# A change to a kernel

A Trainium2 kernel in Tile. Each change is traced through the code before it is run; then its result is given, and at the end why.

## The inputs

From the reference program:

~~~python
D_MODEL = 1024
BATCH = 1
SEQ = 512
DEPTH = 1
BLOCK = 128
EPS = 1e-6
MLA_HEADS = 8
MLA_NOPE = 64
MLA_ROPE = 32
MLA_V = 64
MLA_KV_RANK = 256
ROPE_THETA = 10000.0
DIL_PATTERNS = ((128, 1), (512, 4), (2048, 16))
N_DIL_GROUPS = 3
DIL_HEADS = 8
DIL_HEAD_DIM = 64
N_EXPERT_GROUPS = 4
EXPERTS_PER_GROUP = 8
N_EXPERTS = N_EXPERT_GROUPS * EXPERTS_PER_GROUP
TOP_K_EXPERT = 2
D_FF_EXPERT = 256
MLA_Q_COLS = MLA_HEADS * (MLA_NOPE + MLA_ROPE)
DIL_COLS = 3 * N_DIL_GROUPS * DIL_HEADS * DIL_HEAD_DIM
GATE_COLS = 2 * D_MODEL
IN_COLS = MLA_Q_COLS + MLA_KV_RANK + MLA_ROPE + DIL_COLS + GATE_COLS
DEPTH_2 = 2
HEAD_DIM = 64
MOBA_HEADS = 8
SB_HEADS = 8
MOBA_WIDTH = MOBA_HEADS * HEAD_DIM
SB_WIDTH = SB_HEADS * HEAD_DIM
ATTN_IN = 3 * (MOBA_WIDTH + SB_WIDTH)
ATTN_OUT = MOBA_WIDTH + SB_WIDTH
MOBA_BLOCK = 256
MOBA_TOPK = 3
MOBA_Q_CHUNK = 32
SB_Q_BLOCK = 128
ROPE_THETA_2 = 500000.0
ROPE_DIMS = HEAD_DIM // 4
GDN_HEADS = 8
GDN_HEAD_DIM = 128
GDN_CONV = 4
def setup_inputs(seed=0):
    out = dict(first_inputs(seed))
    for name, value in second_inputs(seed + 1).items():
        if name != "x":
            out[name + "_2"] = value
    return out
def setup_inputs(seed=0):
    import zlib
    import numpy as np
    out = dict(_drawn_inputs(seed))
    spreads = {}
    factors = {'norm_attn': 4.388,
     'b_gate': 8.0,
     'norm_ckv': 5.895,
     'q_norm_mla': 8.0,
     'k_norm_mla': 8.0,
     'q_norm_dil': 8.0,
     'k_norm_dil': 5.146,
     'b_router_group': 59.16,
     'b_router_expert': 21.522,
     'norm_mix_g_2': 3.19,
     'norm_ffn_g_2': 13.592,
     'gdn_norm_g_2': 26.694,
     'norm_ffn': 5.57}
    for name, (base, spread) in spreads.items():
        noise = np.random.default_rng([zlib.crc32(name.encode()), seed]).standard_normal(out[name].shape)
        drawn = base * np.exp(spread * noise) if base else spread * noise
        out[name] = jnp.asarray(drawn.astype(out[name].dtype))
    for name, factor in factors.items():
        out[name] = (out[name] * factor).astype(out[name].dtype)
    return out
~~~

## The kernel

This version passes the check below. Parts that the changes do not touch are left out, as marked.

~~~python
import math
from contextlib import ExitStack
from itertools import zip_longest
import numpy as np
import concourse.bass as bass
import concourse.tile as tile
from concourse import mybir
F32 = mybir.dt.float32
F32R = mybir.dt.float32r
BF = mybir.dt.bfloat16
I32 = mybir.dt.int32
AF = mybir.ActivationFunctionType
OP = mybir.AluOpType
# ... lines 14 to 18 left out
NT = 4
D = 1024
KD = 8
def shape_constants():
# ... lines 23 to 46 left out
    at = {}
# ... lines 48 to 55 left out
class Model:
    def __init__(self, tc, I, out):
        self.tc, self.nc, self.I, self.out = tc, tc.nc, I, out
        self.slots = 64
# ... lines 60 to 71 left out
    def ps(self, tag, name=None, bufs=None, dt=F32, shape=(128, 512)):
        return self.psum.tile(list(shape), dt, name=name or tag, tag=tag,
                              bufs=bufs or {"acc": 3, "s": 2, "t": 2, "o": 1}[tag])
# ... lines 75 to 80 left out
        raw = cut(self.wraw.tile([128, 1024], F32, name="wraw"))
# ... lines 82 to 107 left out
    def proj_tok(self, w, c0, ncols, nk, lhs, consume, tail=3, keep=0):
# ... lines 109 to 117 left out
            accs = {t: self.ps("acc" if t < 3 else "s", name=f"acc{t}") for t in range(NT)}
# ... lines 119 to 125 left out
                accs[t] = self.ps("acc", name="acc")
# ... lines 127 to 146 left out
    def rsqrt_mean(self, pool, ss, n, width, name):
        nc = self.nc
        ms = pool.tile([128, width], F32, name=name + "m")
        rs = pool.tile([128, width], F32, name=name + "r")
# ... lines 151 to 153 left out
    def norm_tile(self, pool, h, src, grow):
# ... lines 155 to 157 left out
        rs = self.rsqrt_mean(pool, ss, D, 1, "nt_")
        nc.vector.scalar_tensor_tensor(h, src, rs[:, :1], grow, op0=OP.mult, op1=OP.mult)
        return rs
    def norm_T(self, pool, t, src, A, B, dst, bufs=2):
# ... lines 162 to 167 left out
        rs = self.rsqrt_mean(self.small, ss, D, 1, "nt_")
# ... lines 169 to 214 left out
        nc.scalar.activation(c, r, AF.Sin, scale=-1.0, bias=self.halfpi[:, :1])
        return s, c
    def run(self, at):
        tc, nc, I = self.tc, self.nc, self.I
        self.at = at
        with ExitStack() as ctx:
            E = self.E = ctx.enter_context
            cp = self.cp = E(tc.tile_pool(name="const", bufs=1))
            self.wraw = E(tc.tile_pool(name="wraw", bufs=3))
            self.whl = E(tc.tile_pool(name="whl", bufs=4))
            self.small = E(tc.tile_pool(name="small", bufs=2))
# ... lines 226 to 229 left out
            self.hp = self.hctx.enter_context(tc.tile_pool(name="hT", bufs=1))
# ... lines 231 to 244 left out
            self.one = cp.tile([128, 1], F32, name="one")
# ... lines 246 to 306 left out
    def first_mix(self):
        tc, nc, I = self.tc, self.nc, self.I
# ... lines 309 to 312 left out
        right = dict(side="right", reuse_waits="tile")
        lhs = lambda k, t: (hh[:, k, t * 128:(t + 1) * 128], hl[:, k, t * 128:(t + 1) * 128])
        rhs = lambda k: (hh[:, k], hl[:, k])
        with ExitStack() as ctx:
            E = ctx.enter_context
            kp = E(tc.tile_pool(name="keep", bufs=1, **right))
            oA = (kp.tile([128, 4, T], F32R, name="oAh"), kp.tile([128, 4, T], F32R, name="oAl"))
            with tc.tile_pool(name="nrm", bufs=2, **right) as np_:
# ... lines 321 to 329 left out
            dp = left.enter_context(tc.tile_pool(name="dil", bufs=2, reuse_waits="tile"))
            dil = Dilated(self, ap, dp, w_in, H)
            with tc.tile_pool(name="soft", bufs=1, reuse_waits="tile") as sp:
# ... lines 333 to 336 left out
            with tc.tile_pool(name="dilq", bufs=1, **right) as qp:
# ... lines 338 to 356 left out
                    ps = self.ps("acc", name="gps")
# ... lines 358 to 365 left out
            with tc.tile_pool(name="dilr", bufs=1, **right) as rp:
                dil.combine(rp, oB)
            X = self.new_x()
# ... lines 369 to 371 left out
            mp = E(tc.tile_pool(name="merge", bufs=2, **right))
            M = self.new_h()
# ... lines 374 to 391 left out
        r = self.wraw.tile([128, 1024], F32, name="wraw")[:n, :128]
# ... lines 393 to 402 left out
        nc, I = self.nc, self.I
        m = self.wraw.tile([128, 1024], F32, name="wraw")[:, :I["masks"].shape[1]]
# ... lines 405 to 424 left out
        nc, I = self.nc, self.I
# ... lines 426 to 428 left out
            raw = self.wraw.tile([128, 1024], F32, name="wraw")
# ... lines 430 to 440 left out
                nc.tensor.matmul(p[32 * g:32 * g + 32, :256], self.cst("ones")[:, :32],
                                 self.acc_ada[:, g * 256:(g + 1) * 256], start=True, stop=True)
# ... lines 443 to 466 left out
    def ada_norm(self, pool, l, part, t, bufs=2):
# ... lines 468 to 471 left out
    def add_out(self, pool, w, nk, lhs, gate, after):
        nc, X = self.nc, self.X
        for c in range(2):
            sl = slice(c * 512, c * 512 + 512)
            def consume(t, ps):
# ... lines 477 to 482 left out
    def second_mix(self):
        tc, nc, I, X = self.tc, self.nc, self.I, self.X
        right = dict(side="right", reuse_waits="tile")
        w_in = I["attn_w_in_2"][0]
        with tc.tile_pool(name="nrm2", bufs=2, **right) as np_:
# ... lines 488 to 492 left out
        with ExitStack() as ctx:
            E = ctx.enter_context
# ... lines 495 to 503 left out
            mp = mctx.enter_context(tc.tile_pool(name="moba", bufs=1, **right))
            wp = mctx.enter_context(tc.tile_pool(name="mobaw", bufs=2, **right))
# ... lines 506 to 521 left out
            def roped(a, evict):
                def consume(t, ps):
# ... lines 524 to 548 left out
            def v_proj(a):
                V = self.new_v(ap)
                def consume(t, ps):
# ... lines 552 to 554 left out
            V = v_proj(2)
# ... lines 556 to 569 left out
                    ps = self.ps("acc", name="sps")
# ... lines 571 to 582 left out
            V = v_proj(5)
# ... lines 584 to 609 left out
            tp = E(tc.tile_pool(name="attn", bufs=2, reuse_waits="tile"))
# ... lines 611 to 617 left out
    def stick_pair(self, ap, sp, q, k, V, p, oB):
        nc = self.nc
        banks = [[(0, 0)], [(1, 0)], [(0, 1), (0, 3)], [(1, 1), (1, 3)], [(0, 2), (1, 2)]]
        Z, at = [], {}
        for b, jobs in enumerate(banks):
            z = self.ps(("acc", "s", "acc", "s", "acc")[b], name="Z")
# ... lines 624 to 658 left out
        for b, jobs in enumerate(banks):
            for s, j in jobs:
                _, o, n = at[s, j]
# ... lines 662 to 676 left out
    def ffn(self, l, after):
        tc, nc, I = self.tc, self.nc, self.I
        right = dict(side="right", reuse_waits="tile")
# ... lines 680 to 683 left out
        with tc.tile_pool(name="hid", bufs=1, **right) as hp, tc.tile_pool(name="hidw", bufs=2, **right) as wp:
# ... lines 685 to 687 left out
            for f in range(NF):
# ... lines 689 to 695 left out
                for j in range(2):
# ... lines 697 to 702 left out
                    self.proj_feat(u, KD, rhs, p)
                    ps.append(p)
                s = wp.tile([128, T], F32, name="ao")
# ... lines 706 to 709 left out
            self.add_out(wp, I["ffn_w_out_2"][l], NF,
# ... lines 711 to 713 left out
    def gdn(self):
        tc, nc, I = self.tc, self.nc, self.I
        right = dict(side="right", reuse_waits="tile")
# ... lines 717 to 719 left out
        NH, C = 8, 128
        xd = self.dram.tile([128, NT, D], F32, name="xd")
        nc.sync.dma_start(xd, self.X)
        self.xctx.close()
        rowd = self.dram.tile([2, NH, T], F32, name="rowd")
        with ExitStack() as ctx:
            E = ctx.enter_context
            mp = E(tc.tile_pool(name="gmain", bufs=1, **right))
            tile_ = lambda nm: mp.tile([128, NH, T], F32, name=nm)
            K, Q, V, X = (tile_(n) for n in ("gk", "gq", "gv", "gx"))
            sp = E(tc.tile_pool(name="gsmall", bufs=1, **right))
            lp = E(tc.tile_pool(name="glev", bufs=1, **right))
# ... lines 732 to 746 left out
            raw = self.wraw.tile([128, 1024], F32, name="wraw")[:, :128].rearrange("p (k n) -> p k n", k=KD)
            nc.sync.dma_start(raw, w_in[:, 4096:4112].rearrange("(k p) n -> p k n", p=128))
            uh = self.whl.tile([128, 1024], F32R, name="whi")[:, :128].rearrange("p (k n) -> p k n", k=KD)
            ul = self.whl.tile([128, 1024], F32R, name="wlo")[:, :128].rearrange("p (k n) -> p k n", k=KD)
# ... lines 751 to 753 left out
            for h in range(3):
                u = self.unit(w_in[:, (8 + h) * 128:(9 + h) * 128].rearrange("(k p) n -> p k n", p=128), KD, 128)
                first.append((u, self.ps("acc", name="gps")))
            self.feat_start(first + [((uh, ul), gab[:16])], KD, rhs)
# ... lines 758 to 764 left out
            def decay():
# ... lines 766 to 771 left out
                nc.vector.tensor_tensor(xs[:, :, :8], pv[:, :, :8], dtb[:, None, :].to_broadcast([128, NT, 8]), op=OP.add)
                nc.vector.tensor_scalar(xs[:, :, 8:], pv[:, :, 8:], -1.0, None, op0=OP.mult)
                nc.scalar.activation(sf, xs, AF.Abs)
                nc.scalar.activation(sf, sf, AF.Exp, scale=-1.0)
                nc.scalar.activation(sf, sf, AF.Ln, bias=self.one[:, :1])
                nc.vector.scalar_tensor_tensor(sf, xs, 0.0, sf, op0=OP.max, op1=OP.add)
                nc.scalar.activation(beta, lbeta, AF.Exp, scale=-1.0)
                g = small("gg")
                nc.vector.scalar_tensor_tensor(g, sf[:, :, :8], -1.0, ea[:, None, :].to_broadcast([128, NT, 8]),
# ... lines 781 to 783 left out
                nc.tensor.matmul(ps[:, 32:64], self.cst("ones"), flat(g), start=True, stop=True)
# ... lines 785 to 795 left out
            def proj(f, consume):
                if f in first:
                    return consume(first[f])
                u = self.unit(w_in[:, f * 128:(f + 1) * 128].rearrange("(k p) n -> p k n", p=128), KD, 128)
                ps = self.ps("acc", name="gps")
                self.proj_feat(u, KD, rhs, ps)
                consume(ps)
            def conved(f, dst):
                def consume(ps):
                    y = cw.tile([128, T], F32, name="gy")
                    w = lambda i: conv[:, i * 24 + f:i * 24 + f + 1]
                    nc.scalar.activation(y, ps, AF.Copy, scale=w(3))
# ... lines 808 to 811 left out
                proj(f, consume)
            def with_norms(f0, dst, extra, between=None):
                SS = self.ps("o", name="gss")
                sqs = []
                for h in range(NH):
# ... lines 817 to 819 left out
                    sqs.append(sq)
# ... lines 821 to 841 left out
            def expo(e, col):
                self.masked = nc.gpsimd.tensor_tensor(e, e, mask[:, None, :].to_broadcast([128, 4, C]), op=OP.add)
# ... lines 844 to 883 left out
            def substitute(count):
                for j in steps[:count]:
                    n = 32 - j
                    tv = V[:, 4, j % 2 * 256:][:, :j * n].rearrange("p (i m) -> p i m", i=j)
                    nc.vector.tensor_tensor(tv, U[:, :j, j:j + 1].to_broadcast([128, j, n]),
                                            W[:, j:j + 1, j:].to_broadcast([128, j, n]), op=OP.mult)
                    nc.vector.tensor_tensor(W[:, :j, j:], W[:, :j, j:], tv, op=OP.subtract)
                del steps[:count]
            Xv = X.rearrange("p h (n c) -> p h n c", n=NT)
            with tc.issue_after(self.masked.ins):
                nc.gpsimd.memset(X, 0.0)
# ... lines 895 to 904 left out
            def between(h):
# ... lines 906 to 908 left out
                elif h < 6:
# ... lines 910 to 924 left out
            def merge(h):
# ... lines 926 to 933 left out
                nc.scalar.activation(u, v4(p), AF.Copy)
# ... lines 935 to 947 left out
                nc.scalar.activation(u[hi, :, lo], p[hi, :, lo], AF.Copy)
# ... lines 949 to 953 left out
            def merges(*heads):
                for _ in zip_longest(*(merge(h) for h in heads)):
# ... lines 956 to 958 left out
            for i, h in enumerate(order):
# ... lines 960 to 964 left out
                nc.scalar.activation(V[:, h], p, AF.Copy)
# ... lines 966 to 972 left out
            Z = BT
            def gate(h):
                def consume(ps):
# ... lines 976 to 978 left out
                proj(24 + h, consume)
            rp = E(tc.tile_pool(name="grec", bufs=2, **right))
            S = E(tc.tile_pool(name="gS", bufs=1, **right)).tile([128, NH, C], F32, name="gS")
            h4 = lambda p: p.rearrange("p (h c) -> p h c", h=4)
            def chunk(n, h0):
                ch = slice(n * C, (n + 1) * C)
                hs = range(h0, h0 + 4)
                e = rp.tile([128, 4, C], F32, name="gea2")
                nc.gpsimd.dma_start(e, drow(1, h0, n * C, [[T, 4], [1, C]]))
                expo(e, lambda i: col[:, n, h0 + i:h0 + i + 1])
                KQ = self.ps("acc", name="gKQ")
                for i, h in enumerate(hs):
                    nc.tensor.matmul(h4(KQ)[:, i], K[:, h, ch], Q[:, h, ch], start=True, stop=True)
                at = rp.tile([128, 4, C], F32, name="gat")
                nc.vector.tensor_tensor(at, h4(KQ), e, op=OP.mult)
                if n:
                    KS = self.ps("s", name="gKS")
                    r = rp.tile([128, 4, C], F32, name="gr")
# ... lines 997 to 1004 left out
                vn = rp.tile([128, 4, C], F32, name="gvn")
                nc.vector.tensor_tensor(vn, h4(VN), beta[:, n, h0:h0 + 4, None].to_broadcast([128, 4, C]), op=OP.mult)
                if n < NT - 1:
# ... lines 1008 to 1010 left out
                    kt = rp.tile([128, 4, C], F32, name="gkt")
                    nc.vector.tensor_tensor(kt, h4(p), kd[:, n, h0:h0 + 4, None].to_broadcast([128, 4, C]), op=OP.mult)
# ... lines 1013 to 1017 left out
                if n:
                    for i, h in enumerate(hs):
                        nc.scalar.activation(o[:, i], h4(QS)[:, i], AF.Copy, scale=eq[:, n, h:h + 1])
                if n < NT - 1:
                    SU = self.ps("acc", name="gSU")
# ... lines 1023 to 1030 left out
                AV = self.ps("acc", name="gAV")
                for i, h in enumerate(hs):
                    nc.tensor.matmul(h4(AV)[:, i], at[:, i], vn[:, i], start=True, stop=True)
                if n:
                    nc.vector.tensor_tensor(o, o, h4(AV), op=OP.add)
                else:
                    nc.scalar.activation(o, h4(AV), AF.Copy)
            def level(n, h0):
                o = Vv[:, h0:h0 + 4, n]
                sq = rp.tile([128, 4, C], F32, name="gr")
                nc.scalar.activation(sq, o, AF.Square)
                ss = rp.tile([128, 4], F32, name="goss")
                nc.vector.tensor_reduce(ss, sq, axis=AX.X, op=OP.add)
                rs = self.rsqrt_mean(rp, ss, C, 4, "go")
                nc.gpsimd.tensor_tensor(o, o, rs[:, :, None].to_broadcast([128, 4, C]), op=OP.mult)
# ... lines 1046 to 1080 left out
            M = self.new_h()
# ... lines 1082 to 1091 left out
        X = self.new_x(side="right")
        hctx = ExitStack()
        self.hp = hctx.enter_context(tc.tile_pool(name="hT2", bufs=1, **right))
        for t in range(NT):
            nc.sync.dma_start(X[:, t], xd[:, t])
        with tc.tile_pool(name="gout", bufs=1, **right) as op_:
            row = self.mod_row(op_, 1, 2, "gate")
            self.add_out(op_, I["gdn_w_out_2"][0], KD,
# ... lines 1100 to 1103 left out
    def new_x(self, **where):
        self.xctx = ExitStack()
        self.X = self.xctx.enter_context(
            self.tc.tile_pool(name="X", bufs=1, reuse_waits="tile", **where)).tile([128, NT, D], F32, name="X")
        return self.X
    def finish(self, pool, t):
        nc, I = self.nc, self.I
        if t == 0:
            self.fin = [x.bitcast(F32).rearrange("p k n -> p (k n)") for x in self.new_h()]
            self.fg = self.bcast_row(self.adap, I["final_norm_g_2"], D, "adaacc")
        h = self.fin[t // 2][:, t % 2 * D:(t % 2 + 1) * D]
        halves = [slice(c * 512, c * 512 + 512) for c in range(2)]
        ss = [self.small.tile([128, 1], F32, name="nt_s") for c in range(2)]
        for c, sl in enumerate(halves):
            nc.scalar.activation(h[:, sl], self.X[:, t, sl], AF.Square, accum_out=ss[c])
        s = self.small.tile([128, 1], F32, name="nss")
        nc.gpsimd.tensor_tensor(s, ss[0], ss[1], op=OP.add)
        rs = self.rsqrt_mean(self.small, s, D, 1, "nt_")
        for sl in halves:
            nc.vector.scalar_tensor_tensor(h[:, sl], self.X[:, t, sl], rs[:, :1], self.fg[:, sl], op0=OP.mult, op1=OP.mult)
            nc.sync.dma_start(self.out[0, t * 128:(t + 1) * 128, sl], h[:, sl])
    def moe(self):
        tc, nc, I, X = self.tc, self.nc, self.I, self.X
        right = dict(side="right", reuse_waits="tile")
        SL = self.slots
        NP, NR = 16, 8
        NS = 13
        self.ada_rate = 0
        M = self.M
        h2d = self.dram.tile([T, D], F32, name="h2d")
        with ExitStack() as ctx:
            E = ctx.enter_context
# ... lines 1136 to 1141 stand in the diff
            fetched = {}
            slots = {8: [rawp.tile([128, 2, 1024], F32, name="eraw") for z in range(NR)],
# ... lines 1144 to 1150 stand in the diff
            queue += [(t, 0, "y") for t in range(NT)]
            size = lambda u: 8 if u[0] in "gy" else 4
            def load(raw, e, u, n):
                part = lambda nm: e(nm).rearrange("(p k) n -> p (k n)", p=128)[:, u:u + n]
                if len(raw.shape) > 2:
                    for j, nm in enumerate(("w_gate", "w_up")):
                        nc.sync.dma_start(raw[:, j], part(nm))
                    return raw.rearrange("p j (k n) -> p k j n", n=256)
                nc.sync.dma_start(raw, part("w_down"))
                return raw.rearrange("p (c n) -> p c n", c=2)
            def gather(x, at):
                nc.gpsimd.indirect_dma_start(
                    out=x, out_offset=None, in_=h2d, in_offset=bass.IndirectOffsetOnAxis(ap=at, axis=0),
                    bounds_check=T - 1, oob_is_err=False)
                return x
            def fetch():
                for job in list(queue):
                    q, i, u = job
                    free = slots[size(u)]
                    if u == "y":
                        free = [r for r in free if not any(r is x for x in kept)]
                    if not free or u == "x" and not routed or u == "y" and len(sent) < NS:
                        continue
                    queue.remove(job)
                    raw = free[0]
                    slots[size(u)] = [r for r in slots[size(u)] if r is not raw]
                    if u == "y":
                        for j in range(2):
                            r = (j * NT + q) * 128
                            nc.sync.dma_start(raw[:, j], self.yd[r:r + 128, :])
                        got = raw
                    elif u == "x":
                        got = gather(raw, gidx[:, q:q + 1])
                    else:
# ... lines 1185 to 1190 stand in the diff
                    return [fetched[q, i, f"d{u - 4}"][1] for i in range(2)]
# ... lines 1192 to 1198 stand in the diff
                fetch()
            grow = self.bcast_row(one, I["norm_ffn"][0], D, "mgrow")
            wr = one.tile([128, KD, 36], F32, name="wr")
            nc.gpsimd.dma_start(wr[:, :, :4], I["w_router_group"][0].rearrange("(k p) n -> p k n", p=128))
            nc.gpsimd.dma_start(wr[:, :, 4:], I["w_router_expert"][0].rearrange("(k p) n -> p k n", p=128))
            gc = self.col(one, I["norm_ffn"][0], 128, KD, "gc")
            nc.vector.tensor_tensor(wr, wr, gc[:, :, None].to_broadcast([128, KD, 36]), op=OP.mult)
            br = one.tile([128, 36], F32, name="br")
            for dst, a in ((br[:, :4], I["b_router_group"][0]), (br[:, 4:], I["b_router_expert"][0])):
                nc.gpsimd.dma_start(dst, bass.AP(tensor=a.tensor, offset=a.offset, ap=[[0, 128], [1, a.shape[0]]]))
            iota, tok = self.cst("iota"), self.cst("tok")
            lg = one.tile([128, NT, 4 + 4 + 32], F32, name="lg")
            nc.vector.memset(lg[:, :, :4], -3e38)
            gm = one.tile([128, NT, 8], F32, name="gm")
            ex = one.tile([128, NT, 8], F32, name="ex")
            oh = kp.tile([128, NT, 2, 32], F32, name="ohe")
            both = one.tile([128, NT, 32], F32, name="both")
# ... lines 1216 to 1221 stand in the diff
                if SL < 64:
                    nc.vector.memset(at, 0.0)
                if w:
                    rw = pool.tile([128, 1], F32, name="rw", bufs=3)
                    nc.vector.tensor_scalar(rw, r, float(-w * SL), None, op0=OP.add)
                    r = rw
                nc.vector.tensor_scalar(at[:, :SL], iota[:, :SL], r, val, op0=OP.is_equal, op1=OP.mult)
                return at
            def gather_rows(pool, w, t, ps, val):
                for j in range(2):
                    at = slot_row(pool, w, t, j, val(j))
# ... lines 1233 to 1238 stand in the diff
                nc.gpsimd.dma_start(h2d[t * 128:(t + 1) * 128, :], h)
                def rest():
                    hT = rp.tile([128, KD, 128], F32, name="h2T")
                    for half in range(2):
                        p = self.ps("t", name="h2p")
                        for k in range(4):
                            c = (half * 4 + k) * 128
                            nc.tensor.transpose(p[:, k * 128:(k + 1) * 128], X[:, t, c:c + 128], self.ident)
                        pv = p.rearrange("p (k n) -> p k n", k=4)
                        if half:
                            nc.scalar.activation(hT[:, 4:], pv, AF.Copy)
# ... lines 1250 to 1252 left out
                    for k in range(KD):
                        nc.tensor.matmul(ps[:, :36], hT[:, k], wr[:, k], start=k == 0, stop=k == KD - 1)
                    pr = rps[:, 32 * t:32 * t + 32]
                    if t:
                        nc.tensor.matmul(pr, self.cst("ones"), pre[:, t - 1], start=True, stop=False)
                    tile_ = lambda n, shape, dt=F32: rp.tile([128] + shape, dt, name=n)
                    nc.vector.scalar_tensor_tensor(lg[:, t, 4:], ps[:, :36], rs[:, :1], br, op0=OP.mult, op1=OP.add)
# ... lines 1260 to 1265 left out
                    nc.vector.tensor_scalar(out, iota[:, 4:8], gif[:, :1], -3e38, op0=OP.not_equal, op1=OP.mult)
                    em = tile_("em", [4, 8])
                    nc.vector.tensor_tensor(em, lg[:, t, 8:].rearrange("p (g i) -> p g i", g=4),
                                            out[:, :, None].to_broadcast([128, 4, 8]), op=OP.add)
# ... lines 1270 to 1272 left out
                    nc.vector.max_index(ei, ex[:, t], em)
                    eif = tile_("eif", [2])
                    nc.vector.tensor_copy(eif, ei[:, :2])
                    nc.vector.tensor_tensor(oh[:, t], iota[:, None, :32].to_broadcast([128, 2, 32]),
                                            eif[:, :, None].to_broadcast([128, 2, 32]), op=OP.is_equal)
                    nc.vector.tensor_tensor(both[:, t], oh[:, t, 0], oh[:, t, 1], op=OP.add)
                    if t:
                        nc.vector.tensor_tensor(pre[:, t], pre[:, t - 1], both[:, t], op=OP.add)
# ... lines 1281 to 1286 stand in the diff
                    gather_rows(rp, 0, t, tps[:, :16], lambda j: tok[:, t + NT * j:t + NT * j + 1])
                return rest
            for c in range(2):
                sl = slice(c * 512, c * 512 + 512)
                def consume(t, ps):
                    nc.vector.tensor_tensor(X[:, t, sl], X[:, t, sl], ps, op=OP.add)
                    if c and t == 0:
                        fetch()
                    return route(t) if c else None
                self.proj_tok(I["w_out"][0], c * 512, 512, KD,
                              lambda k, t: (M[0][:, k, t * 128:(t + 1) * 128], M[1][:, k, t * 128:(t + 1) * 128]), consume)
            kept += [v[:, 2 * i:2 * i + 2] for v in (self.hp.tile([128, 4, 1024], F32, name=n) for n in ("hhi", "hlo"))
                     for i in range(2)]
            slots[8] += kept
            slots[4] += [self.whl.tile([128, 1024], F32, name=n) for i in range(4) for n in ("whi", "wlo")]
            fetch()
            self.flush()
            def tokens(ps, gidx, gf, to=None):
                nc.vector.tensor_scalar(gf, ps, 0.0, 1e6, op0=OP.is_equal, op1=OP.mult)
                nc.vector.scalar_tensor_tensor(gf, ps, -1.0, gf, op0=OP.add, op1=OP.add)
                if to is not None:
                    nc.vector.tensor_copy(to, gf)
                    second = one.tile([128, 16], F32, name="second")
# ... lines 1310 to 1318 left out
            nc.tensor.matmul(total, self.cst("ones"), pre[:, NT - 1], start=True, stop=True)
            most = kp.tile([128, 1], F32, name="most")
            nc.vector.reduce_max(most, total, axis=AX.X)
            mosti = kp.tile([128, 1], I32, name="mosti")
            nc.vector.tensor_copy(mosti, most)
            ng = one.tile([128, NT, 1], F32, name="ng")
            nc.vector.tensor_scalar(ng, gm[:, :, :1], -1.0, None, op0=OP.mult)
            gs = one.tile([128, NT], F32, name="gs")
            ge = one.tile([128, NT, 4], F32, name="ge")
            for t in range(NT):
                nc.scalar.activation(ge[:, t], lg[:, t, 4:8], AF.Exp, bias=ng[:, t, :], accum_out=gs[:, t:t + 1])
            e2 = one.tile([128, NT], F32, name="e2")
            nc.vector.tensor_tensor(e2, ex[:, :, 1], ex[:, :, 0], op=OP.subtract)
            nc.scalar.activation(e2, e2, AF.Exp)
            dn = one.tile([128, NT], F32, name="dn")
# ... lines 1334 to 1336 left out
            nc.vector.tensor_tensor(cw[:, 1], cw[:, 0], e2, op=OP.mult)
            tp.close()
            wp = E(tc.tile_pool(name="moew", bufs=2, **right))
            bp = E(tc.tile_pool(name="moeb", bufs=1, **right))
            span = bp.tile([128, T], F32, name="span")
            def pair(get, then, gf_, wg_, to_=None):
                if to_ is None:
                    oh = wp.tile([128, T], F32R, name="oh", bufs=1)
# ... lines 1345 to 1352 stand in the diff
                    pv = p.rearrange("p (k n) -> p k n", k=4)
                    if half:
                        nc.vector.tensor_copy(xT[:, 4:], pv)
                    else:
                        nc.scalar.activation(xT[:, :4], pv, AF.Copy)
                then("x")
                yield
                def products(out, a, k, us, kk, start, stop):
# ... lines 1361 to 1363 left out
                ps = self.ps("acc", name="eps_")
                for u in range(4):
                    us = get(u)
                    for kk in range(2):
                        k = 2 * u + kk
                        products(ps, xT, k, us, kk, k == 0, k == KD - 1)
# ... lines 1370 to 1372 left out
                sg = wp.tile([128, 256], F32, name="sg", bufs=1)
# ... lines 1374 to 1379 left out
                eT = wp.tile([128, 2, 128], F32, name="eT", bufs=1)
                nc.scalar.activation(eT, p[:, :256].rearrange("p (k n) -> p k n", k=2), AF.Copy)
# ... lines 1382 to 1389 left out
                if to_ is not None:
                    y = wp.tile([128, D], F32, name="y")
                    nc.scalar.activation(y[:, :512], py[0], AF.Copy, scale=wg_)
                    nc.vector.tensor_scalar(y[:, 512:], py[1], wg_, None, op0=OP.mult)
                    nc.gpsimd.indirect_dma_start(
                        out=self.yd, out_offset=bass.IndirectOffsetOnAxis(ap=to_, axis=0), in_=y, in_offset=None,
                        bounds_check=2 * T - 1, oob_is_err=False)
                    sent.append(True)
                    return
                yh = wp.tile([128, 2, 512], F32R, name="yh", bufs=1)
                yl = wp.tile([128, 2, 512], F32R, name="yl", bufs=1)
                for c in range(2):
                    nc.scalar.activation(yh[:, c], py[c], AF.Copy, scale=wg_)
# ... lines 1403 to 1405 left out
                for t in range(NT):
                    for c in range(2):
                        ps = self.ps("acc", name="cps")
# ... lines 1409 to 1411 left out
                        nc.vector.tensor_tensor(X[:, t, sl], X[:, t, sl], ps, op=OP.add)
# ... lines 1413 to 1415 left out
            for t in range(NT):
                nc.vector.tensor_scalar(span[:, t * 128:t * 128 + 128], iota, 128.0 * t, None, op0=OP.add)
            with tc.If(cnt > SL):
                with tc.tile_pool(name="ovf", bufs=1, side="right") as fp:
                    for w in range(1, T // SL):
                        tabs = [fp.tile([128, 16], dt, name=n) for n, dt in (("fg", I32), ("fs", F32), ("fw", F32))]
# ... lines 1422 to 1428 left out
                        with tc.For_i(0, NP) as q:
# ... lines 1430 to 1432 left out
                            raw = lambda: self.wraw.tile([128, 1024], F32, name="wraw")
# ... lines 1434 to 1437 left out
                                load(raw(), w(i), 1024 * (u - 4), 1024) for i in range(2)]
                            for _ in pair(get, lambda u: None, *cols[1:]):
                                pass
            nc.scalar.activation(most, most, AF.Silu)
            for t in range(NT):
                gather_rows(bp, 0, t, tps[:, 16:32], weight(t))
            nc.vector.tensor_copy(wgt, tps[:, 16:32])
            before, now = iter(()), None
# ... lines 1446 to 1453 stand in the diff
                                  *(v[:, q:q + 1] for v in (gf, wgt, dest)[:3 if q < NS else 2]))
            for q in range(NP + 1):
                now = now or make(q)
                if q == 0:
                    go(now), go(now)
                after = make(q + 1) if q < NP - 1 else iter(())
                for g in (after, now, before, now, before, now, before, now, after, before, before, before):
                    go(g)
                before, now = now, after
                if q == NP - 1:
                    for t in range(NT):
                        y = take(t, "y")
                        for j in range(2):
                            nc.vector.tensor_tensor(X[:, t], X[:, t], y[:, j], op=OP.add)
                        done(t, "y")
    def mla(self, ap, sp, w_in, lhs, oA, right, dil):
        tc, nc, I = self.tc, self.nc, self.I
        with tc.tile_pool(name="mla", bufs=1, **right) as mp, tc.tile_pool(name="mlaw", bufs=2, **right) as wp, \
                tc.tile_pool(name="more", bufs=1, **right) as self.more:
            gkv = self.bcast_row(mp, I["norm_ckv"][0], 256, "gkv")
            zero = self.adap.tile([128, D], F32, name="adaacc")
            nc.gpsimd.memset(zero, 0.0)
            self.yd = self.dram.tile([2 * T, D], F32, name="yd")
# ... lines 1477 to 1480 left out
            def ckv_consume(t, ps):
                junk = wp.tile([128, 4, 96], F32, name="qsq").rearrange("p h d -> p (h d)")[:, :256]
                ss = wp.tile([128, 1], F32, name="css")
                nc.scalar.activation(junk, ps[:, :256], AF.Square, accum_out=ss)
                nc.scalar.activation(kr[:, t], ps[:, 256:288], AF.Copy)
                nc.scalar.activation(junk[:, :32], kr[:, t], AF.Square, accum_out=krs[:, t:t + 1])
                rs = self.rsqrt_mean(wp, ss, 256, 1, "c")
                cn = wp.tile([128, 4, 96], F32, name="qx").rearrange("p h d -> p (h d)")[:, :256]
                nc.vector.scalar_tensor_tensor(cn, ps[:, :256], rs[:, :1], gkv, op0=OP.mult, op1=OP.mult)
# ... lines 1490 to 1497 left out
            self.proj_tok(w_in, 768, 288, KD, lhs, ckv_consume, keep=1)
# ... lines 1499 to 1510 left out
            for nm in ("q", "k"):
                g = self.bcast_row(mp, I[nm + "_norm_mla"][0], 96, "g" + nm)
                rope[nm] = tabs = [mp.tile([128, NT, 32], F32, name=f"rt{nm}{i}") for i in range(2)]
                for tb, src in zip(tabs, (cs, sn)):
                    for z in range(2):
                        lo = 64 + 16 * z
                        nc.vector.tensor_tensor(tb[:, :, 16 * z:16 * z + 16], src,
                                                g[:, None, lo:lo + 16].to_broadcast([128, NT, 16]), op=OP.mult)
# ... lines 1519 to 1524 left out
            V = self.new_v(ap)
            def heads_T(x, nh, h0, t, dst, gc):
# ... lines 1527 to 1529 left out
                nc.scalar.activation(dst[:, h0:h0 + nh, t * 128:(t + 1) * 128],
                                     p[:96].rearrange("p (h n) -> p h n", h=nh), AF.Copy, scale=gc[:, :1])
            def q_chunk(c, qT):
                def consume(t, ps):
                    x = wp.tile([128, 4, 96], F32, name="qx")
                    v = ps[:, :384].rearrange("p (h d) -> p h d", h=4)
                    nc.scalar.activation(x, v, AF.Copy)
                    sq = wp.tile([128, 4, 96], F32, name="qsq")
                    nc.scalar.activation(sq, x, AF.Square)
                    ss = wp.tile([128, 4], F32, name="qss")
                    nc.vector.tensor_reduce(ss, sq, axis=AX.X, op=OP.add)
                    rs = self.rsqrt_mean(wp, ss, 96, 4, "q")
                    nc.vector.tensor_tensor(x, x, rs[:, :, None].to_broadcast([128, 4, 96]), op=OP.mult)
                    self.rope_tok(nc.gpsimd, wp, x[:, :, 64:], *(r[:, t, None, :].to_broadcast([128, 4, 32]) for r in rope["q"]))
                    return lambda: heads_T(x, 4, 0, t, qT, gcol["q"])
                self.proj_tok(w_in, 384 * c, 384, KD, lhs, consume, keep=1)
            def kv_chunk(c, kT):
                def consume(t, ps):
                    v = ps.rearrange("p (h d) -> p h d", h=4)
                    nc.scalar.activation(V[:, t, 4 * c:4 * c + 4], v[:, :, 64:], AF.Copy)
                    x = wp.tile([128, 4, 96], F32, name="qx")
                    nc.scalar.activation(x[:, :, :64], v[:, :, :64], AF.Copy)
                    sq = wp.tile([128, 4, 96], F32, name="qsq")
                    nc.scalar.activation(sq[:, :, :64], x[:, :, :64], AF.Square)
                    ss = wp.tile([128, 4], F32, name="qss")
                    nc.vector.tensor_reduce(ss, sq[:, :, :64], axis=AX.X, op=OP.add)
                    nc.vector.tensor_scalar(ss, ss, krs[:, t:t + 1], None, op0=OP.add)
                    rs = self.rsqrt_mean(wp, ss, 96, 4, "q")
                    nc.vector.tensor_tensor(x[:, :, :64], x[:, :, :64], rs[:, :, None].to_broadcast([128, 4, 64]), op=OP.mult)
                    nc.vector.tensor_tensor(x[:, :, 64:], kr[:, t, None, :].to_broadcast([128, 4, 32]),
                                            rs[:, :, None].to_broadcast([128, 4, 32]), op=OP.mult)
                    return lambda: heads_T(x, 4, 0, t, kT, gcol["k"])
                clhs = lambda k, t: (cT[0][:, k, t * 128:(t + 1) * 128], cT[1][:, k, t * 128:(t + 1) * 128])
                self.proj_tok(I["w_ukv"][0], 512 * c, 512, 2, clhs, consume, keep=1)
# ... lines 1564 to 1584 left out
class Dilated:
    def __init__(self, M, ap, dp, w_in, H):
        self.M, self.ap, self.dp, self.w_in, self.H = M, ap, dp, w_in, H
        nc, cp, I = M.nc, M.cp, M.I
        self.qT, self.kT, self.V = {}, {}, {}
    def load_gains(self):
        nc, I = self.M.nc, self.M.I
# ... lines 1592 to 1598 left out
        M, nc = self.M, self.M.nc
# ... lines 1600 to 1611 left out
    def normed(self, g, a, evict):
        M, nc, dp = self.M, self.M.nc, self.dp
        def consume(t, ps):
# ... lines 1615 to 1618 left out
            nc.vector.tensor_reduce(ss, sq, axis=AX.X, op=OP.add)
            rs = M.rsqrt_mean(dp, ss, 64, 8, "d")
            x = dp.tile([128, 8, 64], F32, name="dx")
            nc.vector.tensor_tensor(x, v, rs[:, :, None].to_broadcast([128, 8, 64]), op=OP.mult)
# ... lines 1623 to 1629 left out
        M.proj_tok(self.w_in, 1056 + (a * 3 + g) * 512, 512, KD, self.lhs(g), consume, keep=1)
    def q(self, g, pool):
# ... lines 1632 to 1637 left out
        def evict(t, p):
            sl = slice(t * 128, t * 128 + 128)
            nc.scalar.activation(q[:64, :, 0, sl], p[:64], AF.Copy, scale=self.gains[:64, 0, g:g + 1])
            nc.vector.tensor_scalar(q[64:, :, 1, sl], p[64:], self.gains[64:, 0, g:g + 1], None, op0=OP.mult)
        self.normed(g, 0, evict)
    def k(self, g):
        nc = self.M.nc
        k = self.kT[g] = self.dp.tile([128, 4, T], F32, name="dk", bufs=1)
        def evict(t, p):
            nc.scalar.activation(k[:, :, t * 128:t * 128 + 128], p, AF.Copy, scale=self.gains[:, 1, g:g + 1])
        self.normed(g, 1, evict)
    def v(self, g):
        M, nc = self.M, self.M.nc
        V = self.V[g] = M.new_v(self.ap)
        def consume(t, ps):
            nc.scalar.activation(V[:, t].rearrange("p h d -> p (h d)"), ps, AF.Copy)
        M.proj_tok(self.w_in, 1056 + (6 + g) * 512, 512, KD, self.lhs(g), consume)
# ... lines 1655 to 1660 left out
    def pair(self, g, p):
        M, nc, dp, ap = self.M, self.M.nc, self.dp, self.ap
# ... lines 1663 to 1668 left out
        for job in jobs:
# ... lines 1670 to 1680 left out
            nc.vector.reduce_max(mx[:, :nj], Sv, axis=AX.X)
# ... lines 1682 to 1695 left out
            for j, (s, i) in enumerate(job):
                for b in range(n // 128):
                    z = len(blocks)
                    nc.tensor.transpose(PT[:, z * 128:(z + 1) * 128], Pv[:, j, b * 128:(b + 1) * 128], M.ident)
                    blocks.append((s, i, i - (n // 128 - 1) + b))
# ... lines 1701 to 1711 left out
    def combine(self, bp, oB):
        M, nc = self.M, self.M.nc
# ... lines 1714 to 1721 left out
        nc.vector.tensor_tensor(w, m, mx[:, None].to_broadcast([128, 3, NT, 8]), op=OP.subtract)
# ... lines 1723 to 1729 left out
        nc.vector.tensor_tensor(w, w, z[:, None].to_broadcast([128, 3, NT, 8]), op=OP.mult)
        oT = self.oT
        for p in range(4):
            for g in range(3):
                r = bp.tile([128, NT, 2, 64], F32, name="drep", bufs=3)
                src = w[:, g, :, 2 * p:2 * p + 2, None].to_broadcast([128, NT, 2, 64])
                if g % 2:
                    nc.vector.tensor_copy(r, src)
                else:
                    nc.scalar.activation(r, src, AF.Copy)
# ... lines 1740 to 1746 left out
_INS = ["x", "positions", "norm_attn", "w_in", "b_gate", "norm_ckv", "w_ukv", "q_norm_mla", "k_norm_mla",
        "q_norm_dil", "k_norm_dil", "w_o_mla", "w_o_dil", "w_out", "norm_ffn", "w_router_group",
# ... lines 1749 to 1752 left out
def kernel(**inputs):
    import concourse.bacc as bacc
    from concourse.bass_utils import run_bass_kernel_spmd
    consts, at = shape_constants()
    nc = bacc.Bacc("TRN2", target_bir_lowering=False, num_devices=1)
    arrays, I = {}, {}
    for name in _INS + list(consts):
        a = np.ascontiguousarray(consts[name] if name in consts else inputs[name])
        arrays[f"in_{name}_dram"] = a
        I[name] = nc.dram_tensor(f"in_{name}_dram", a.shape, mybir.dt.from_np(a.dtype), kind="ExternalInput").ap()
    out = nc.dram_tensor("out_0_dram", (1, T, D), F32, kind="ExternalOutput").ap()
    with tile.TileContext(nc) as tc:
        Model(tc, I, out).run(at)
    r = run_bass_kernel_spmd(nc, [arrays], core_ids=[0])
    return r.results[0]["out_0_dram"]
~~~

## The check

Each version is built for the chip and then run in the instruction-level simulator with its race detector on. The run must end, and the outputs must be finite and agree with the reference within bounds. A version can fail by a data race, a semaphore race, a deadlock, NaN or inf, wrong values, a read of memory that it has not written, or a refusal by the build. The simulator fills memory that was never written with NaN and refuses most reads of bytes that still belong to an earlier tile. Tile gives a tile its slot at its first write; tiles of one tag take their slots in the order in which the code first writes them, while other ready work may be reordered; a deadlock over slots is found when the kernel is built.

## Change 1, to the kernel above

~~~diff
--- before.py
+++ after.py
@@ -1136,6 +1136,7 @@
             kp = E(tc.tile_pool(name="moek", bufs=1, **right))
             rawp = E(tc.tile_pool(name="moeraw", bufs=NR, **right))
             one4 = E(tc.tile_pool(name="moerow", bufs=1, **right))
+            xp = E(tc.tile_pool(name="moex", bufs=2, **right))
             tp = ExitStack()
             rp = tp.enter_context(tc.tile_pool(name="rout", bufs=2, **right))
             one = tp.enter_context(tc.tile_pool(name="rout1", bufs=1, **right))
@@ -1144,7 +1145,7 @@
                      4: [one4.tile([128, 1024], F32, name="erow")]}
             queue, kept, routed, sent = [], [], [], []
             for q in range(NP + 1):
-                if 2 < q < NP - 1:
+                if 3 < q < NP - 1:
                     queue.append((q + 1, 0, "x"))
                 queue += [(q - z, i, u) for z, u in ((0, "g0"), (1, "d0"), (0, "g1"), (1, "d1"))
                           for i in range(2) if 0 <= q - z < NP]
@@ -1185,6 +1186,8 @@
                         got = load(raw, lambda nm: I[nm][0][2 * q + i], 1024 * int(u[1]), 1024)
                     fetched[q, i, u] = raw, got
             def take(q, u):
+                if (q, u) == (0, "x"):
+                    return None
                 if u in ("x", "y"):
                     return fetched[q, 0, u][1]
                 if u > 3:
@@ -1192,7 +1195,7 @@
                 r = u % 2 * 2
                 return [fetched[q, i, f"g{u // 2}"][1][:, r:r + 2] for i in range(2)]
             def done(q, u):
-                if u in (0, 2):
+                if u in (0, 2) or (q, u) == (0, "x"):
                     return
                 name = {1: "g0", 3: "g1", 4: "d0", 5: "d1"}.get(u, u)
                 slots[size(name)] += [fetched.pop((q, i, name))[0] for i in range(1 if name in ("x", "y") else 2)]
@@ -1216,6 +1219,10 @@
             pre = one.tile([128, NT, 32], F32, name="pre")
             rank = kp.tile([128, NT, 2], F32, name="rank")
             rps, tps = self.ps("o", name="rps"), self.ps("s", name="tps")
+            gk = one.tile([128, KD], F32, name="gk")
+            nc.gpsimd.dma_start(gk, I["norm_ffn"][0].rearrange("(p k) -> p k", k=KD))
+            xT0 = xp.tile([128, KD, 128], F32, name="xT")
+            x0 = []
             def slot_row(pool, w, t, j, val):
                 at = pool.tile([128, 64], F32, name="at", bufs=3)
                 r = rank[:, t, j:j + 1]
@@ -1233,6 +1240,28 @@
                     e = oh[:, t, j].rearrange("p (q i) -> p i q", i=2)
                     for i in range(2):
                         nc.tensor.matmul(ps[64 * i:64 * i + 64], at, e[:, i], start=j + t == 0, stop=j + t == NT)
+            def first_tokens(t, rs, pr):
+                if t == 0:
+                    x0.extend(self.ps("acc", name="xp0") for half in range(2))
+                w = rp.tile([128, 2], F32, name="fw")
+                nc.vector.tensor_scalar(w, both[:, t, :2], rs[:, :1], None, op0=OP.mult)
+                at = rp.tile([128, 2], F32, name="fr")
+                nc.vector.tensor_copy(at, pr[:, :2])
+                ones = rp.tile([128, 2, 64], F32, name="fo")
+                if SL < 64:
+                    nc.vector.memset(ones, 0.0)
+                for i in range(2):
+                    nc.vector.tensor_scalar(ones[:, i, :SL], iota[:, :SL], at[:, i:i + 1], w[:, i:i + 1],
+                                            op0=OP.is_equal, op1=OP.mult)
+                for k in range(KD):
+                    nc.tensor.matmul(x0[k // 4][:, k % 4 * 128:k % 4 * 128 + 128], X[:, t, k::8],
+                                     ones.rearrange("p i s -> p (i s)"), start=t == 0, stop=t == NT - 1)
+                if t < NT - 1:
+                    return
+                for k in range(4):
+                    nc.scalar.activation(xT0[:, k], x0[0][:, k * 128:k * 128 + 128], AF.Copy, scale=gk[:, k:k + 1])
+                nc.vector.tensor_tensor(xT0[:, 4:], x0[1].rearrange("p (k n) -> p k n", k=4),
+                                        gk[:, 4:, None].to_broadcast([128, 4, 128]), op=OP.mult)
             def route(t):
                 h = rp.tile([128, D], F32, name="nh")
                 rs = self.norm_tile(rp, h, X[:, t], grow)
@@ -1281,6 +1310,7 @@
                     else:
                         nc.vector.tensor_copy(pre[:, 0], both[:, 0])
                     nc.tensor.matmul(pr, self.cst("below"), both[:, t], start=t == 0, stop=True)
+                    first_tokens(t, rs, pr)
                     rm = tile_("rm", [2, 32])
                     nc.vector.tensor_tensor(rm, oh[:, t], pr[:, None, :].to_broadcast([128, 2, 32]), op=OP.mult)
                     nc.vector.tensor_reduce(rank[:, t], rm, axis=AX.X, op=OP.add)
@@ -1345,8 +1375,8 @@
                     nc.gpsimd.tensor_scalar(oh, span, gf_, None, op0=OP.is_equal)
                 yield
                 x = get("x")
-                xT = wp.tile([128, KD, 128], F32, name="xT")
-                for half in range(2):
+                xT = xT0 if x is None else xp.tile([128, KD, 128], F32, name="xT")
+                for half in range(0 if x is None else 2):
                     p = self.ps("t", name="xp")
                     for k in range(4):
                         nc.tensor.transpose(p[:, k * 128:k * 128 + 128], x[:, half * 4 + k::8], self.ident)
@@ -1446,8 +1476,8 @@
             go = lambda g: next(g, None)
             xg = bp.tile([128, 1024], F32, name="xg")
             nc.gpsimd.memset(xg, 0.0)
-            slots[4] += [self.wraw.tile([128, 1024], F32, name="wraw") for _ in range(3)] + [xg]
-            queue[:0] = [(q, 0, "x") for q in range(4)]
+            slots[4] += [xg] + [self.wraw.tile([128, 1024], F32, name="wraw") for _ in range(3)]
+            queue[:0] = [(q, 0, "x") for q in range(1, 5)]
             routed.append(True)
             fetch()
             make = lambda q: pair(lambda u: take(q, u), lambda u: done(q, u),
~~~

### Trace

1. The diff, hunk by hunk.
- Pool `moex`, bufs=2, is opened under the routing pools.
- The "x" jobs queued in the loop now start at q=4 (pair 5).
- `take(0, "x")` returns None and `done(0, "x")` returns early.
- `gk` is loaded in `one`, `xT0` is declared in `xp`, and `x0` is an empty list.
- New `first_tokens` uses two PSUM "acc" tiles named `xp0`, the `rp` tiles `fw`, `fr` and `fo`, 8 matmuls per t, and an eviction at t=3.
- It is called in `rest()` after the `pr` matmul.
- `pair` takes `xT` from `xT0` or from `xp`, and skips the transposes when x is None.
- `slots[4]` is reordered, and the front of the queue becomes q = 1..4.

2. Queue bookkeeping. In the old code the loop queued q+1 for q=3..14, that is 4..15, and the front held 0..3. Now the loop has q=4..14, giving 5..15, and the front has 1..4. Together these are 1..15, and q=0 is served by `take`. No `fetched[0, 0, "x"]` exists, and neither `take` nor `done` touches it. The reorder keeps the same four buffers, and `xg` is memset before `fetch()`. This closes.

3. Does the index layout match the old path? The old transposes take `x[:, half * 4 + k::8]`, so row p of plane k is feature 8p+k. The new stationary operand `X[:, t, k::8]` is [128 tokens, 128 features] with the same features. The moving operand `ones` is [128 tokens, 2*64]. The output is [feature p, slot], with columns 0-63 for expert 0 and 64-127 for expert 1. `gk` comes from "(p k) -> p k" with k=8, so gk[p,k] is gain 8p+k. The layout agrees.

4. Operands and values. `both[:, t, :2]` is written before the call and marks membership in experts 0 and 1. The table code uses "(q i)" with i=2, so these are pair 0. `pr[:, :2]` is complete after the `below` matmul with stop=True. `w = both * rs`, and the one-hot compares `iota` with the rank. Both pointer scalars are F32 [128,1]. Unselected tokens get weight 0, so unused slots become 0. `xT0[:, :4]` is written by ScalarE with `scale=gk[:, k:k+1]`. The rest is written by a VectorE multiply with one PSUM input, which is legal. `X[:, t]` is complete, because `route(t)` is returned only under c=1 and after the add.

5. Slot supply for "acc" (bufs 3). `x0` holds two slots from t=0 until the t=3 eviction. Could this starve the projection? The projection accumulators end at the `X[:, t, sl]` add, which does not depend on `x0`. One slot remains to cycle. Within `rest()`, the `ps` used by the router is read before `first_tokens`; its tag is in omitted lines. No printed pair of "acc" tiles must be live together with `x0` before `self.flush()`. The internals of `proj_tok` are left out, so its interleaving is not decided here, but no cycle shows.

6. Space. `xT` moves from `moew` (2 x 4096 bytes) to `moex` (2 x 4096). The expert phase is unchanged. The routing phase grows by 8 KiB, plus about 1 KiB for `fo` and the small tiles. The total there cannot be formed because other pools are left out.

7. Overflow branch. `pair` under `tc.For_i` takes `xT` from `xp` while `xT0` is still live for pair 0. One slot of two remains, and each body uses one tile. There is no fault in the printed lines.

8. The PSUM accumulation. The lines are:
`nc.tensor.matmul(x0[k // 4][:, k % 4 * 128:k % 4 * 128 + 128], X[:, t, k::8], ..., start=t == 0, stop=t == NT - 1)`.
`x0[0]` is [128, 512] F32, 2048 bytes per partition, exactly one bank. It holds four accumulation groups, k=0..3, in columns 0-127, 128-255, 256-383 and 384-511. All four stay open from t=0 to t=3. Is each start confined to its own columns?

9. The Trainium skill's PSUM page states that a first matmul clears the written bits of the whole 2 KiB bank on the quadrants it writes, not just its own columns. It also states that two groups open at once in one bank and quadrant cannot both use that flag. All outputs cover 128 partitions, hence all four quadrants. By hand, for `x0[0]` at t=0:
- k=0, start: all bits cleared, columns 0-127 written and set.
- k=1, start: all bits cleared, those of 0-127 included; columns 128-255 set.
- k=2, start: cleared again; columns 256-383 set.
- k=3, start: cleared again; only columns 384-511 remain set.
The data of k=0..2 is still there, but its bits are clear.

10. At t=1, k=0 has start=False and finds its bits clear, so it overwrites columns 0-127 and sets the bits. The t=0 sum is gone. The same holds for k=1 and k=2. For k=3 the bits are set, so it adds correctly. At t=2 and t=3 all bits are set and every group adds. The final planes k=0, 1, 2 hold tokens 128..511 only, and plane 3 holds all. `x0[1]` behaves the same: planes 4, 5, 6 lose t=0 and plane 7 is right.

11. Could another line save this? There is no memset of `x0` with starts removed, and no t-inner loop that finishes one k before the next starts. The order is t outer, by separate calls to `rest()`, and k inner. TensorE writes land in issue order. Even if the scheduler permuted the four independent k within t=0, the last starter would still clear the other three. Tile orders the accesses but does not alter these flags.

12. Do the neighbouring printed groups differ? `gather_rows` holds groups open over t, but its two outputs `ps[64 * i:64 * i + 64]` lie in different quadrants, so their starts do not meet. In `KQ` and `AV` each matmul has start=True and stop=True, so clearing bits loses nothing. The router `pr` finishes its group within each t. The new code alone has open groups side by side in the same quadrants.

13. Consequence. A token of the first 128 routed to expert 0 or 1 gets six of eight feature planes equal to 0 in its slot of `xT0`, since later tiles contribute 0 there. Gate and up products then come from a quarter of the features. The expert output is finite and wrong, goes to `yd` through `dest`, and is added to X. Only if no token of tile 0 chose experts 0 or 1 would the loss vanish. With 128 tokens and two choices over 32 experts, even routing gives about 16 such assignments, though the scaled router biases may skew it.

14. Weighing. The lost t=0 contribution is certain on every schedule and finite. The build-time risks (slots of "acc", routing-phase space) are unproven in the printed lines. No race is seen, since Tile orders the new accesses. The forecast is a completed run with values that differ from the reference.

Verdict before the run: it gives wrong values (chance of passing: 6 in 100).

### Result

The version deadlocked.

~~~text
DeadlockException: Deadlock detected!
Tile xT_6331 (needed by I-6199, BassTileConditionalBlock from kernel.py::1448) is waiting for a slot of tag 'xT' (without tag= or offset=, a tile's tag is its name) of pool 'moex' (bufs=2); only 1 of that tag's slots is held (by xT_5526), but this control-flow block can't start until as many are free as its body uses.
If the tiles on a line above must be live at the same time, raise bufs= for their tag or give some of them another tag.
  line 1794, in kernel: with tile.TileContext(nc) as tc:
~~~

## Trying a fix

The `BassTileConditionalBlock`, likely `tc.If(cnt > SL)`, needs slots of tag `xT` in `moex`; one of two is held, by `xT_5526`, evidently `xT0`. Its body traces `pair` for w=1..7 (512/64 windows), so its demand likely reaches both slots. `xT0`, written in routing, is read only by pair 0 after the block, so neither yields. Step 7 counted one tile per loop body. Declaring `xT0` under the shared name set this off. One slot each under separate names frees the block within the same 8 KiB. Steps 8 to 11 name a second fault, hidden here: interleaved starts in one bank. Closing each k over all t cures it; the four one-hots can wait in `xT0[:, 4:]`.

~~~diff
--- before.py
+++ after.py
@@ -1137,5 +1137,5 @@
             rawp = E(tc.tile_pool(name="moeraw", bufs=NR, **right))
             one4 = E(tc.tile_pool(name="moerow", bufs=1, **right))
-            xp = E(tc.tile_pool(name="moex", bufs=2, **right))
+            xp = E(tc.tile_pool(name="moex", bufs=1, **right))
             tp = ExitStack()
             rp = tp.enter_context(tc.tile_pool(name="rout", bufs=2, **right))
@@ -1222,5 +1222,5 @@
             gk = one.tile([128, KD], F32, name="gk")
             nc.gpsimd.dma_start(gk, I["norm_ffn"][0].rearrange("(p k) -> p k", k=KD))
-            xT0 = xp.tile([128, KD, 128], F32, name="xT")
+            xT0 = xp.tile([128, KD, 128], F32, name="xT0")
             x0 = []
             def slot_row(pool, w, t, j, val):
@@ -1242,11 +1242,9 @@
                         nc.tensor.matmul(ps[64 * i:64 * i + 64], at, e[:, i], start=j + t == 0, stop=j + t == NT)
             def first_tokens(t, rs, pr):
-                if t == 0:
-                    x0.extend(self.ps("acc", name="xp0") for half in range(2))
                 w = rp.tile([128, 2], F32, name="fw")
                 nc.vector.tensor_scalar(w, both[:, t, :2], rs[:, :1], None, op0=OP.mult)
                 at = rp.tile([128, 2], F32, name="fr")
                 nc.vector.tensor_copy(at, pr[:, :2])
-                ones = rp.tile([128, 2, 64], F32, name="fo")
+                ones = xT0[:, 4 + t].rearrange("p (i s) -> p i s", i=2)
                 if SL < 64:
                     nc.vector.memset(ones, 0.0)
@@ -1254,9 +1252,11 @@
                     nc.vector.tensor_scalar(ones[:, i, :SL], iota[:, :SL], at[:, i:i + 1], w[:, i:i + 1],
                                             op0=OP.is_equal, op1=OP.mult)
-                for k in range(KD):
-                    nc.tensor.matmul(x0[k // 4][:, k % 4 * 128:k % 4 * 128 + 128], X[:, t, k::8],
-                                     ones.rearrange("p i s -> p (i s)"), start=t == 0, stop=t == NT - 1)
                 if t < NT - 1:
                     return
+                x0.extend(self.ps("acc", name="xp0") for half in range(2))
+                for k in range(KD):
+                    for z in range(NT):
+                        nc.tensor.matmul(x0[k // 4][:, k % 4 * 128:k % 4 * 128 + 128], X[:, z, k::8],
+                                         xT0[:, 4 + z], start=z == 0, stop=z == NT - 1)
                 for k in range(4):
                     nc.scalar.activation(xT0[:, k], x0[0][:, k * 128:k * 128 + 128], AF.Copy, scale=gk[:, k:k + 1])
~~~

With `xT0` apart, the block's one-slot tag `xT` is free at its start. Later pairs share that slot; each likely finishes its gate products before the next pair's evictions, so no cycle is expected. Each k now closes before another starts, and Tile orders overwriting `xT0[:, 4:]` after its reads. Scratch `fo` disappears, so space shrinks by 1 KiB. Scheduling behind the block and left-out lines remain the risk; a pass is likelier than not. Chance of passing: 77 in 100.

The patched version passed the check.

The pass confirms that giving `xT0` its own tag frees the block: a cure. It gives up the second `xT` slot for pairs 1 to 15 and holds the matmuls of `first_tokens` until t=3. That the gate products end in time for one slot was a guess at left-out yields. The PSUM hunk was not run alone, so no run shows its need; the patched version was not run on a chip.

## Why change 1 failed

The rule comes from the message: a control-flow block starts only when as many slots of a tag are free as its body uses. Here one slot of two was free and that was too few, so the body's use counted as both. A slot that is held until after the block is missing from that count. Before the change `xT` came from `moew`, a pool opened after routing, and no printed line wrote a tile of that tag ahead of the block.

On a chip. The build stops while the instructions are being ordered, so no program exists and nothing reaches a chip.

The trace in hindsight. Step 7 reached the right place and closed it wrongly: "One slot of two remains, and each body uses one tile." The printed `for w in range(1, T // SL)` is a Python loop inside the `If`, so every pass traces a further `xT`. Seeing that several such tiles can use both slots of bufs=2, and that the readers of `xT0` are traced after the block, would have raised the question. The exact start rule comes from the message.

Step 14 then called the build-time slot risk unproven, naming "acc" alone, and ranked wrong values first. Its forecast of a completed run is false.

Steps 8 to 10 follow the Trainium skill's rule on bank-wide clearing by a first matmul, and that fault is real by the page. Its effect was not run, since the build stopped earlier. The patched version does not have it: with k outside and z inside, each column group ends before the next one starts.

To carry over. When a change makes a tile live across a control-flow block whose body writes the same pool tag, ask how many of that tag's slots the body uses, unrolled Python passes included. The body's tiles may take turns on a slot: the patched version passed with a single slot for the `xT` tiles of all the passes. Where the body does not use the held tile and that tile's last reads cannot go ahead of the block, as with `xT0` here, its slot has to come on top of what the body uses, unrolled Python passes included, or the held tile or the body's tiles can get a tag of their own.
